# A change to a kernel

A Trainium2 kernel in Tile for eight cores. Each change is traced through the code before it is run; then its result is given, and at the end why.

## The inputs

From the reference program:

~~~python
D_MODEL = 1024
BATCH = 1
SEQ = 512
DEPTH = 2
CHUNK = 64
Q_BLOCK = 128
N_BUCKETS = 32
MAX_DISTANCE = 128
EPS = 1e-6
A_HEADS = D_MODEL // 256
A_QK_DIM = 64
A_V_DIM = 2 * A_QK_DIM
A_WIDTH = A_HEADS * A_V_DIM
CONV_CH = D_MODEL // 2
CONV_WIDTH = 31
EVEN_IN = 3 * A_WIDTH + 2 * CONV_CH
GLA_HEADS = 4
GLA_KEY = D_MODEL // 2
GLA_VAL = D_MODEL
GLA_DK = GLA_KEY // GLA_HEADS
GLA_DV = GLA_VAL // GLA_HEADS
GATE_RANK = 16
GATE_TAU = 16.0
ODD_IN = 2 * GLA_KEY + 2 * GLA_VAL + GATE_RANK
PEER_HEADS = 8
N_KEYS = 128
N_EXPERTS = N_KEYS * N_KEYS
PEER_TOPK = 16
PEER_KEY_DIM = 256
PEER_HALF = PEER_KEY_DIM // 2
TOKEN_BLOCK = 128
kernel_name = "hybrid_diffattn_conformer_gla_peer"
_drawn_inputs = setup_float32
def setup_float32(seed: int = 0) -> dict:
    key = jax.random.key(0)
    ks = iter(jax.random.split(key, 32))
    f32 = jnp.float32
    n_even = (DEPTH + 1) // 2
    n_odd = DEPTH // 2
    def nrm(shape, scale):
        return jax.random.normal(next(ks), shape, f32) * scale
    def gain(shape):
        return 1.0 + nrm(shape, 0.02)
    return {
        "x": nrm((BATCH, SEQ, D_MODEL), 1.0),
        "rel_bias": nrm((N_BUCKETS, A_HEADS), 0.1),
        "ln_mix": gain((DEPTH, D_MODEL)),
        "ln_ffn": gain((DEPTH, D_MODEL)),
        "even_w_in": nrm((n_even, D_MODEL, EVEN_IN), D_MODEL ** -0.5),
        "lam_q1": nrm((n_even, A_QK_DIM), 0.1),
        "lam_k1": nrm((n_even, A_QK_DIM), 0.1),
        "lam_q2": nrm((n_even, A_QK_DIM), 0.1),
        "lam_k2": nrm((n_even, A_QK_DIM), 0.1),
        "subln_g": gain((n_even, A_V_DIM)),
        "conv_w": nrm((n_even, CONV_WIDTH, CONV_CH), CONV_WIDTH ** -0.5),
        "conv_b": nrm((n_even, CONV_CH), 0.02),
        "conv_ln_g": gain((n_even, CONV_CH)),
        "conv_ln_b": nrm((n_even, CONV_CH), 0.02),
        "even_w_out": nrm((n_even, A_WIDTH + CONV_CH, D_MODEL), (A_WIDTH + CONV_CH) ** -0.5),
        "odd_w_in": nrm((n_odd, D_MODEL, ODD_IN), D_MODEL ** -0.5),
        "w_gate2": nrm((n_odd, GATE_RANK, GLA_KEY), GATE_RANK ** -0.5),
        "b_gate2": nrm((n_odd, GLA_KEY), 0.1),
        "gla_norm_g": gain((n_odd, GLA_DV)),
        "odd_w_out": nrm((n_odd, GLA_VAL, D_MODEL), GLA_VAL ** -0.5),
        "peer_w_query": nrm((DEPTH, D_MODEL, PEER_HEADS * PEER_KEY_DIM), D_MODEL ** -0.5),
        "peer_sub_keys": nrm((DEPTH, PEER_HEADS, 2, N_KEYS, PEER_HALF), PEER_HALF ** -0.5),
        "peer_u": nrm((DEPTH, N_EXPERTS, D_MODEL), D_MODEL ** -0.5),
        "peer_v": nrm((DEPTH, N_EXPERTS, D_MODEL), 0.25),
        "ln_final": gain((D_MODEL,)),
    }
def setup_float32(seed=0):
    import zlib
    import numpy as np
    out = dict(_drawn_inputs(seed))
    spreads = {}
    factors = {'lam_q1': 63.302,
     'conv_ln_g': 2.825,
     'conv_ln_b': 3.035,
     'gla_norm_g': 14.551,
     'ln_final': 8.117,
     'ln_ffn': 3.034,
     'subln_g': 2.951}
    for name, (base, spread) in spreads.items():
        noise = np.random.default_rng([zlib.crc32(name.encode()), seed]).standard_normal(out[name].shape)
        drawn = base * np.exp(spread * noise) if base else spread * noise
        out[name] = __import__('jax').numpy.asarray(drawn.astype(out[name].dtype))
    for name, factor in factors.items():
        out[name] = (out[name] * factor).astype(out[name].dtype)
    return out
def setup_inputs():
    return {k: jnp.asarray(v).astype(jnp.bfloat16) for k, v in setup_float32(0).items()}
~~~

## The kernel

This version passes the check below. Parts that the changes do not touch are left out, as marked.

~~~python
import math
import numpy as np
from concourse import bass, mybir
F32 = mybir.dt.float32
F16 = mybir.dt.float16
BF16 = mybir.dt.bfloat16
I32 = mybir.dt.int32
ACT = mybir.ActivationFunctionType
OP = mybir.AluOpType
AX = mybir.AxisListType
RG = [list(range(8))]
C8 = ("core_a", "core_b", "hbm")
C4 = ("core_a", "core_b")
NG = 2
T = 512
GT = T // NG
D = 1024
# ... lines 18 to 28 left out
def _bucket(rel):
    nb, me = 16, 8
    ret = np.where(rel > 0, nb, 0)
    n = np.abs(rel)
    nf = np.maximum(n, 1).astype(np.float32)
    large = me + (np.log(nf / np.float32(me)) / np.float32(math.log(16.0)) * np.float32(nb - me)).astype(np.int32)
    large = np.minimum(large, nb - 1)
    return ret + np.where(n < me, n, large)
# ... lines 37 to 39 left out
        self.pe, self.dve, self.act, self.lat, self.at = pe, dve, act, lat, at
class _Stream:
    def __init__(self, gen, after=(), t0=0.0, prio=0.0):
        self.gen, self.t0, self.prio = gen, t0, prio
        self.after = [a if isinstance(a, tuple) else (a, 0.0) for a in after]
# ... lines 45 to 47 left out
class _Clock(dict):
    def dma(self, nbytes):
        self["dma"] = max(self["dma"], self["now"] + 1.0) + max(nbytes / 345e3, 0.36)
        return self["dma"] + 1.0
def _weave(streams, clk):
    streams = sorted(streams, key=lambda s: s.prio)
    while True:
        best = []
        for s in streams:
            if s.done or any(not a.done for a, _ in s.after):
                continue
            if not s.started:
                s.started = True
                s.ready = max([s.t0] + [a.ready + lag for a, lag in s.after])
                s.cost = next(s.gen)
            c = s.cost
            start = max(s.ready, c.at)
            for r in ("pe", "dve", "act"):
                if getattr(c, r):
                    start = max(start, clk[r])
                    break
            best.append((start, s))
# ... lines 70 to 72 left out
        lo = min(b[0] for b in best)
        start, s = next(b for b in best if b[0] <= lo + 0.25)
        c = s.cost
        t = clk["now"] = start
        if c.pe:
            t = clk["pe"] = max(t, clk["pe"]) + c.pe
        e = t
        for r in ("dve", "act"):
            w = getattr(c, r)
            if w:
                clk[r] = max(t, clk[r]) + w
                e = max(e, clk[r])
# ... lines 85 to 89 left out
C = _Step
def kernel(tc, ins, outs):
    nc = tc.nc
    V, S, P, G, SY = nc.vector, nc.scalar, nc.tensor, nc.gpsimd, nc.sync
    ET = mybir.EngineType
    clk = _Clock(pe=0.0, dve=0.0, act=0.0, dma=0.0, now=0.0)
    AT = {}
    pid = SY.partition_id()
    p64 = SY.snap(pid * 64)
    p128 = SY.snap(pid * 128)
    hd = SY.snap((pid // 2) * 128)
    from contextlib import ExitStack
    with ExitStack() as es:
# ... lines 103 to 109 stand in the diff
        es.enter_context(tc.manual_schedule(engines={ET.PE, ET.Activation, ET.DVE, ET.SP}))
        def coll(out_ap, in_ap, stream, **kw):
            with tc.collective(replica_groups=RG, shared_outs=[out_ap], sems=1, stream=stream) as cc:
                (recv,) = cc.sems
                n = cc.remote_dma_broadcast_einops(out_ap, in_ap, remote_sem=recv, **kw)
                cc.wait_inc(recv, n, acquire=[out_ap])
        def bmm(ps):
# ... lines 117 to 119 left out
        def const(arr, dt, name, pool=cst, tag=None):
            t = pool.tile(list(arr.shape), dt, name=name, **({"tag": tag} if tag else {}))
            d = nc.inline_tensor(np.ascontiguousarray(arr), name=name + "_c")
            SY.dma_start(t[:], d[:])
            return t
        eye = np.eye(128, dtype=np.float32)
        x_nat = one.tile([128, 4, D], BF16, name="x_nat", tag="t8")
        xv = ins["x"][0].rearrange("(t p) d -> p t d", p=128)
        SY.dma_start(x_nat[:, 0:2, :], xv[:, 0:2, :])
        AT["x0"] = clk.dma(2 ** 19)
        w_in = ins["even_w_in"][0].rearrange("(k p) c -> p k c", p=128)
        wa0 = one.tile([128, 8, 384], BF16, name="wa0", tag="wab")
        gp = one.tile([81, 128], F16, name="gp")
        gpb = gp[:].bitcast(BF16)
        V.memset(gp[:], 0.0)
        id16 = const(eye.astype(np.float16), F16, "id16")
        cvw = ins["conv_w"][0]
        SY.dma_start(gpb[0:16, :], ins["ln_mix"].rearrange("l (k p) -> (l k) p", p=128))
        SY.dma_start(gpb[64:79, :], cvw[0:30, :].rearrange("(k o) c -> k (o c)", o=2))
        SY.dma_start(gpb[79:80, 0:64], cvw[30:31, :])
# ... lines 140 to 145 stand in the diff
                         ins[n][0].rearrange("(r c) -> r c", c=64).unsqueeze(1).broadcast_to([8, 2, 64]))
# ... lines 147 to 167 stand in the diff
        g_ffn = [gn[:, 16:24], gn[:, 24:32]]
        g_fin = gn[:, 32:40]
        g_sub = gn[:, 40:41]
        g_gla = gn[:, 41:43]
        lngh = gn[:, 43:51]
# ... lines 173 to 179 stand in the diff
        ones16 = cst.tile([128, 128], BF16, name="ones16")
        V.memset(ones16[:], 1.0)
        onesc = cst.tile([128, 128], F16, name="onesc")
        V.memset(onesc[:], 1.0 / 1024.0)
        onescb = cst.tile([128, 128], BF16, name="onescb")
        V.memset(onescb[:], 1.0 / 1024.0)
        qT = one.tile([128, T], F16, name="qT", tag="qT")
# ... lines 187 to 192 left out
        wg2 = cst.tile([32, 128], BF16, name="wg2")
        V.memset(wg2[:], 0.0)
        za = one.tile([32, GT], F16, name="za")
        V.memset(za[:], 1.0)
        V.tensor_copy(idb[:], id16[:])
        wo0 = one.tile([128, 8, D], BF16, name="wo0", tag="wo")
        nlam = cst.tile([128, 1], F32, name="nlam")
        bt = cst.tile([128, 512], F16, name="bt")
        diag = one.tile([128, 16, 128], BF16, name="diag", tag="sxy")
        hT = [one.tile([128, 8, GT], F16, name=f"hT{g}", tag=f"ag{g}") for g in range(NG)]
        XT = [one.tile([128, 8, 32], F32, name=f"XT{g}") for g in range(NG)]
        state = one.tile([128, 128], F32, name="state")
        iota4 = cst.tile([128, 128, 4], F16, name="iota4")
        iotn = cst.tile([128, 128], I32, name="iotn")
        tri_t = cst.tile([128, 128], F16, name="tri")
        cind_t = cst.tile([128, 2], F16, name="cind")
        skT = one.tile([128, 16, 128], BF16, name="skT")
        WQ, VT, UT, WB, WO1 = [None], [None], [None], [None], [None]
        RA, XN, AG, RQ, JF, GR, CO, RV = ([None] * NG for _ in range(8))
        def rsqrt(x, y, a, b):
            w = x.shape[-1] / 960.0
            st = C(dve=0.07 + w, lat=0.1)
            yield st
            V.tensor_scalar(a.bitcast(I32), x.bitcast(I32), 1, None, OP.logical_shift_right)
            yield st
            V.tensor_scalar(y.bitcast(I32), a.bitcast(I32), -1.0, float(0x5F3759DF), OP.mult, OP.add)
            for _ in range(2):
                yield st
                V.tensor_tensor(b, y, x, OP.mult)
                yield st
                V.scalar_tensor_tensor(b, b, -0.5, y, OP.mult, OP.mult)
                yield st
                V.scalar_tensor_tensor(y, b, 1.5, y, OP.add, OP.mult)
        ss0 = cst.tile([128, 4], F32, name="ss0")
        r0t = [cst.tile([128, 3, 2], F32, name=f"r0t{g}") for g in range(NG)]
        def rsq_act(y, ps, scale):
            S.activation(y, ps, ACT.Ln, scale=scale, bias=epst[0:ps.shape[0], :])
            S.activation(y, y, ACT.Exp, scale=-0.5)
        LNEXP = "natural_log_exp_and_others"
        def st_vec():
            yield C(pe=0.1, dve=0.2, at=AT["gp"])
            tp = ptp.tile([128, 8, 128], BF16, name="tpg", tag="tp")
            P.transpose(tp[:, 0, 0:81], gpb[:, :], idb[0:81, 0:81])
            V.tensor_copy(gn[:], tp[:, 0, 0:81])
            yield C()
# ... lines 238 to 245 stand in the diff
            V.tensor_scalar_mul(gn[:, 43:59], gn[:, 43:59], 0.5)
            lamp = one.tile([128, 2, 64], F32, name="lamp", tag="bo0")
            V.tensor_tensor(lamp[:], lamt[:, 0:4:2, :], lamt[:, 1:4:2, :], OP.mult)
            lams = cst.tile([128, 2], F32, name="lams")
            V.tensor_reduce(lams[:], lamp[:], AX.X, OP.add)
            lame = cst.tile([128, 2], F32, name="lame")
# ... lines 252 to 264 stand in the diff
            V.tensor_scalar(s, s, 1.0 / D, EPS, OP.mult, OP.add)
            yield from rsqrt(s, r[:, 0, :], r[:, 1, :], r[:, 2, :])
            for j in range(2):
                yield C(dve=0.4)
                tt = 2 * g + j
                xs = two.tile([128, D], F16, name="xs", tag="ohA")
                V.tensor_scalar(xs[:], x_nat[:, tt, :], r[:, 0, j:j + 1], None, OP.mult)
                yield C(pe=0.8, dve=0.0 if j else 0.6, act=0.9 if j else 0.0, lat=0.2)
                tp = ptp.tile([128, 8, 128], F16, name="tpx", tag="tp")
                for k in range(8):
                    P.transpose(tp[:, k, :], xs[:, k * 128:(k + 1) * 128], id16[:])
                if j:
                    S.copy(hT[g][:, :, j * 128:j * 128 + 128], tp[:])
# ... lines 278 to 286 stand in the diff
                P.matmul(fps[:, 0:hi - lo], rbb[:], oh_t[:, lo:hi], start=True, stop=True)
                S.copy(frow[:, lo:hi], fps[:, 0:hi - lo])
# ... lines 289 to 317 stand in the diff
            c0 = g * GT
            yield C(pe=1.05, dve=0.33, act=0.26)
            ps = bmm("a")
            for k in range(8):
                P.matmul(ps[:, 0:256], wa[:, k, 0:128], h[:, k, :], start=k == 0, stop=k == 7)
            V.tensor_scalar_mul(qT[0:64, c0:c0 + GT], ps[0:64, 0:256], 0.125)
            S.copy(kT[0:64, c0:c0 + GT], ps[64:128, 0:256])
            yield C(pe=1.05, dve=0.8, act=0.3)
            ps = bmm("a")
            for k in range(8):
                P.matmul(ps[:, 0:256], wa[:, k, 128:256], h[:, k, :], start=k == 0, stop=k == 7)
            th = one.tile([64, GT], F32, name="th", tag="gt")
            S.activation(th[:], ps[64:128, 0:256], ACT.Tanh, scale=0.5)
            V.tensor_scalar(th[:], th[:], 0.5, 0.5, OP.mult, OP.add)
            V.tensor_tensor(ub[0:64, 30 + c0:30 + c0 + GT], ps[0:64, 0:256], th[:], OP.mult)
            V.tensor_copy(ub[64:128, 29 + c0:29 + c0 + GT], ub[0:64, 30 + c0:30 + c0 + GT])
            yield C(pe=1.05, act=0.3)
            ps = bmm("a")
            for j in range(2):
                for k in range(8):
                    P.matmul(ps[:, j * 128:(j + 1) * 128], h[:, k, j * 128:(j + 1) * 128], wa[:, k, 256:384],
                             start=k == 0, stop=k == 7)
            S.copy(vv[:, 2 * g:2 * g + 2, :], ps[:, 0:256].rearrange("p (j c) -> p j c", j=2))
        SA = [one.tile([128, 8, 64], F16, name=f"sndA{g}", tag=f"snd{g}") for g in range(NG)]
        def st_ac(g):
            c0 = g * GT
            yield C(pe=2.1, act=0.4)
            ps = bmm("a")
# ... lines 346 to 351 stand in the diff
            w = nk / 960.0
            yield C(pe=0.4, dve=0.07 + w, lat=0.1)
# ... lines 354 to 363 stand in the diff
            rz = two.tile([128, 1], F32, name="rz")
            V.reciprocal(rz[:], zz[:])
            V.tensor_scalar(pe[:, 0:nk], pe[:, 0:nk], rz[:], None, OP.mult)
            yield C(pe=0.1 * (j + 1), act=0.1 + w, lat=0.1)
# ... lines 368 to 374 stand in the diff
            for b in range(j + 1):
                P.matmul(po[:, 0:128], vv[:, b, :], pT[:, b, :], start=b == 0, stop=b == j)
            S.copy(SA[g][:, jl * 4:jl * 4 + 4, 0:32], po[:, 0:128].rearrange("p (s t) -> p s t", t=32))
        def st_ax(g):
            yield C(lat=3.0)
            rcv = one.tile([128, 8, 64], F16, name=f"rcvA{g}", tag=f"rcvA{g}")
            RA[g] = rcv
            coll(rcv[:], SA[g][:], f"g{g}", rearrange="R p S c -> S p R c")
        def rs_tiles(g, n):
            t = [one.tile([128, n], F32, name=f"rs{k}{g}_{n}", tag=f"rs{k}{g}_{n}") for k in range(4)]
            return [u[:] for u in t]
        def norm(g, gn_, out_dt, act=True):
            x = XT[g]
            if act:
                S.preload_act_table_set(LNEXP)
            yield C(act=0.3, dve=0.35)
            sq = one.tile([128, 8, 32], BF16, name=f"nsq{g}", tag=f"sq{g}")
            S.activation(sq[:], x[:], ACT.Square)
            xg = one.tile([128, 8, 32], F32, name=f"nxg{g}", tag=f"xg{g}")
            V.tensor_tensor(xg[:], x[:], gn_.unsqueeze(2).broadcast_to([128, 8, 32]), OP.mult)
            m, y, a, b = rs_tiles(g, 32)
            if act:
                yield C(pe=0.22, act=0.3, lat=0.5)
            else:
                yield C(pe=0.22, dve=0.1, lat=0.3)
            ps = bsm(g, "n")
            for k in range(8):
                P.matmul(ps[:, 0:32], ones16[:], sq[:, k, :], start=k == 0, stop=k == 7)
            if act:
                rsq_act(y, ps[:, 0:32], 1.0 / D)
            else:
                V.tensor_scalar(m, ps[:, 0:32], 1.0 / D, EPS, OP.mult, OP.add)
                yield from rsqrt(m, y, a, b)
            yield C(dve=0.34, lat=0.1)
            xn = one.tile([128, 8, 32], out_dt, name=f"xn{g}", tag=f"xn{g}")
            V.tensor_tensor(xn[:], xg[:], y.unsqueeze(1).broadcast_to([128, 8, 32]), OP.mult)
            XN[g] = xn
        def gather(g, kmajor=False):
            ag = one.tile([128, 8, 8, 32], F16, name=f"ag{g}", tag=f"ag{g}")
            AG[g] = ag
            xn = XN[g]
# ... lines 416 to 428 left out
        def st_b1(g):
# ... lines 430 to 442 left out
            yield from rsqrt(m, y, a, b)
            yield C(dve=0.26, lat=0.1)
            ca = one.tile([128, 4, 32], F16, name=f"bca{g}", tag=f"bca{g}")
            V.scalar_tensor_tensor(ca[:].rearrange("p h t -> p (h t)"), ov, g_sub, y, OP.mult, OP.mult)
            CA[g] = ca
        CA, CC = [None] * NG, [None] * NG
        def st_b2(g):
# ... lines 450 to 453 left out
            for k in range(8):
                P.matmul(pm[:, 0:32], onesc[:], rcv[:, k, 32:64], start=k == 0, stop=k == 7)
# ... lines 456 to 462 left out
            S.activation(csq[:], cen[:], ACT.Square)
            yield C(pe=0.13, dve=0.1, lat=0.3)
            pv = bsm(g, "b")
            for k in range(8):
                P.matmul(pv[:, 0:32], onescb[:], csq[:, k, :], start=k == 0, stop=k == 7)
            m, y, a, b = rs_tiles(g, 32)
            V.tensor_scalar_add(m, pv[:, 0:32], EPS)
            yield C(dve=0.34)
            V.tensor_tensor(cen[:], cen[:], lngh.unsqueeze(2).broadcast_to([128, 8, 32]), OP.mult)
            yield from rsqrt(m, y, a, b)
            yield C(dve=0.34, lat=0.1)
            V.tensor_tensor(cen[:], cen[:], y.unsqueeze(1).broadcast_to([128, 8, 32]), OP.mult)
            yield C(dve=0.34, lat=0.1)
            V.tensor_tensor(cen[:], cen[:], lnbh.unsqueeze(2).broadcast_to([128, 8, 32]), OP.add)
            yield C(act=0.3, lat=0.1)
            tn = one.tile([128, 8, 32], F32, name=f"ctn{g}", tag=f"xg{g}")
            S.activation(tn[:], cen[:], ACT.Tanh)
            yield C(dve=0.4, lat=0.1)
            cc = one.tile([128, 4, 32], F16, name=f"bcc{g}", tag=f"bcc{g}")
            for i in range(2):
                q = slice(64 * i, 64 * i + 64)
                V.scalar_tensor_tensor(cc[q, :, :], tn[q, i:8:2, :], 1.0, cen[q, i:8:2, :], OP.add, OP.mult)
# ... lines 485 to 539 stand in the diff
            xn = XN[g]
            q = one.tile([128, 16, 32], F16, name=f"rq{g}", tag="kT" if g else "qT")
            RQ[g] = q
            for h in range(2):
# ... lines 544 to 550 stand in the diff
            q = RQ[g]
            yield C(pe=0.45, dve=0.6, lat=0.1)
            sc = bsm(g, "sc")
            for h in range(8):
                for p in range(2):
                    s = (h % 2) * 2 + p
                    P.matmul(sc[32 * (h // 2):32 * (h // 2) + 32, s * 128:(s + 1) * 128], q[:, 2 * h + p, :],
                             skT[:, 2 * h + p, :], start=True, stop=True)
            sxy = one.tile([128, 2, 4, 128], F32, name="sxy", tag="sxy")
            sx = sxy[:, 0]
# ... lines 561 to 563 left out
            sy = sxy[:, 1]
# ... lines 565 to 575 left out
            yield from top16([v16[:, s // 2, s % 2, :] for s in range(4)], [sx[:, s, :] for s in range(4)],
# ... lines 577 to 582 left out
            def grid(src, dst):
                o = 0
                for a, n, b in SEG:
                    V.tensor_tensor(dst[:, :, o:o + n * b].rearrange("p h (a b) -> p h a b", b=b),
                                    src[:, :, 0, a:a + n].unsqueeze(3).broadcast_to([128, 2, n, b]),
                                    src[:, :, 1, 0:b].unsqueeze(2).broadcast_to([128, 2, n, b]), OP.add)
# ... lines 589 to 607 left out
            V.tensor_scalar(ctmp[:], e[:], -1.0, 1.0, OP.mult, OP.add)
            V.reciprocal(ctmp[:], ctmp[:])
            V.scalar_tensor_tensor(e[:], e[:], 1.0, ctmp[:], OP.add, OP.mult)
            for h in hs:
                V.scalar_tensor_tensor(e[:, h, :], cand[:, h, :], c16[:, h, 15:16], e[:, h, :], OP.is_ge, OP.mult)
            yield C(dve=0.6)
            z = one.tile([128, 2], F32, name="z")
            V.scalar_tensor_tensor(code[:], e[:], 1000.0, code[:], OP.mult, OP.add)
            V.tensor_tensor(ctmp[:], e[:], e[:], OP.mult)
            V.tensor_reduce(z[:], ctmp[:], AX.X, OP.add)
            m16 = one.tile([128, 32], F32, name="m16")
            yield from top16([m16[:, h * 16:h * 16 + 16] for h in hs], [code[:, h, :] for h in hs],
# ... lines 620 to 626 left out
            V.tensor_scalar(rzb[:], rz[:].unsqueeze(2).broadcast_to([128, 2, 16]), 1e-6, None, OP.mult)
# ... lines 628 to 640 left out
            V.tensor_tensor(gu[:], gu[:], gu[:], OP.mult)
            V.tensor_tensor(jf[:, 2, :], gu[:], zT[:], OP.mult)
        def st_rg(g):
            jf = JF[g]
            def tb(i, lo, n):
                return jf[:, i, lo * 4:(lo + n) * 4].rearrange("p (b t) -> p b t", t=4).unsqueeze(2).broadcast_to([128, n, 128, 4])
            gs = one.tile([128, 8, 16, 32], F16, name="gs", tag="t8")
# ... lines 648 to 654 stand in the diff
                V.tensor_tensor(B[:], B[:], tb(2, b0, 2), OP.mult)
                yield C(pe=0.9, act=0.96, lat=-0.96)
                for b in range(2):
                    pg = bsm(g, "g")
                    for t in range(4):
                        P.matmul(pg[:, t * 128:(t + 1) * 128], B[:, b, :, t], A[:, b, :, t], start=True, stop=True)
                    t0 = (b0 + b) * 4
                    S.copy(gs[:, :, :, t0:t0 + 4].rearrange("p s i t -> p t (s i)"), pg[:].rearrange("p (t c) -> p t c", t=4))
            yield C(lat=4.5)
            gr = one.tile([128, 8, 16, 32], F16, name=f"gr{g}", tag=f"gr{g}")
            GR[g] = gr
            coll(gr[:].rearrange("p r i t -> p r (i t)"), gs[:].rearrange("p r i t -> p r (i t)"), f"g{g}",
                 rearrange="R p S c -> S p R c")
        def st_u(g):
            ut, ag = UT[0], AG[g]
            co = one.tile([128, 16, GT], F16, name=f"co{g}", tag=f"co{g}")
            CO[g] = co
            for i0 in range(0, 16, 2):
                ps = bmm("u")
                for i in range(2):
                    yield C(pe=1.05, act=0.48 if i else 0.0, lat=-0.48 if i else 0.0)
                    for k in range(8):
# ... lines 677 to 700 stand in the diff
            coll(rcv[:].rearrange("p r k t -> p r (k t)"), snd[:].rearrange("p r k t -> p r (k t)"), f"g{g}",
                 rearrange="R p S c -> S p R c")
        def reduce(g):
            yield C(pe=1.05, dve=0.34, lat=0.2)
            rcv = RV[g]
            ps = bsm(g, "r")
            for r in range(8):
                P.matmul(ps[:, 0:256], id16[:], rcv[:, r, :, :].rearrange("p k t -> p (k t)"), start=r == 0, stop=r == 7)
            V.tensor_tensor(XT[g][:], ps[:, 0:256].rearrange("p (k t) -> p k t", t=32), XT[g][:], OP.add)
        def st_lg():
            yield C()
            clk.dma(2 ** 21)
            w2 = ins["odd_w_in"][0].rearrange("(k p) c -> p k c", p=128)
            wb = one.tile([128, 8, 528], BF16, name="wb", tag="wab")
            WB[0] = wb
            SY.dma_start(wb[:, :, 0:128], w2[:, :, bass.ds(hd, 128)])
            SY.dma_start(wb[:, :, 128:256], w2[:, :, bass.ds(512 + hd, 128)])
            SY.dma_start(wb[:, :, 256:384], w2[:, :, bass.ds(1024 + p128, 128)])
            SY.dma_start(wb[:, :, 384:512], w2[:, :, bass.ds(2048 + p128, 128)])
            SY.dma_start(wb[:, :, 512:528], w2[:, :, 3072:3088])
            SY.dma_start(wg2[0:16, :], ins["w_gate2"][0])
            SY.dma_start(wg2[16:17, :], ins["b_gate2"][:, :])
            tri = np.zeros((128, 128), np.float32)
            cind = np.zeros((128, 2), np.float32)
# ... lines 725 to 728 left out
            for t, arr, n in ((tri_t, tri, "tri"), (cind_t, cind, "cind")):
                d = nc.inline_tensor(arr.astype(np.float16), name=n + "_c")
                SY.dma_start(t[:], d[:])
        def st_lw():
            yield C()
            clk.dma(2 ** 21)
            wo1 = one.tile([128, 8, D], BF16, name="wo1", tag="wo")
            WO1[0] = wo1
            SY.dma_start(wo1[:], ins["odd_w_out"][0].rearrange("(k p) c -> p k c", p=128))
        def st_c1(g):
            yield from reduce(g)
            yield from norm(g, g_mix[1], F16, g == 0)
# ... lines 741 to 743 left out
        def st_g(g):
# ... lines 745 to 814 left out
            snd = one.tile([128, 8, 48], F32, name=f"sndG{g}", tag=f"snd{g}")
# ... lines 816 to 821 left out
            P.matmul(pss[:, 0:256], ones16[:], osq[:], start=True, stop=True)
            V.tensor_copy(snd[:, :, 16:48], pss[:, 0:256].rearrange("p (s t) -> p s t", t=32))
            rcv = one.tile([128, 8, 48], F32, name=f"rcvG{g}", tag=f"rcvA{g}")
            RG_[g] = rcv
            coll(rcv[:], snd[:], f"g{g}", rearrange="R p S c -> S p R c")
        def st_h(g):
# ... lines 828 to 832 left out
            V.tensor_tensor(m.rearrange("p (h t) -> p h t", t=32), ssv[:, 0:8:2, :], ssv[:, 1:8:2, :], OP.add)
            yield C(dve=0.2, lat=0.1)
            V.tensor_scalar(m, m, 1.0 / 256, EPS, OP.mult, OP.add)
            yield from rsqrt(m, y, a, b)
            yield C(dve=0.5, lat=0.1)
            cat = one.tile([128, 8, 32], F16, name=f"hcat{g}", tag=f"sq{g}")
            for i in range(2):
                V.scalar_tensor_tensor(cat[:, i:8:2, :], og[:, i:8:2, :], g_gla[:, i:i + 1],
                                       y.rearrange("p (h t) -> p h t", t=32), OP.mult, OP.mult)
            yield from w_out(g, WO1[0], [cat[:, i, :] for i in range(8)])
            yield from norm(g, g_ffn[1], F16, g == 0)
            yield C(lat=0.2)
            gather(g)
        YA = [None] * NG
        def st_f(g):
            yield from reduce(g)
            yield from norm(g, g_fin, F16)
            y = XN[g]
            yield C(pe=0.9, act=0.9)
            tp = ptp.tile([128, 8, 128], F16, name="tpy", tag="tp")
            for k in range(8):
                P.transpose(tp[0:32, k, :], y[:, k, :], id16[:])
            yo = two.tile([32, D], BF16, name="yo", tag="ohA")
            S.copy(yo[:], tp[0:32, :, :].rearrange("p k d -> p (k d)"))
            ya = one.tile([32, 8, D], BF16, name=f"ya{g}", tag="wo" if g else "utq")
            coll(ya[:], yo[:], f"g{g}", repeat="R t d -> S t R d")
            SY.dma_start(outs[0][0, g * GT:(g + 1) * GT, :].rearrange("(r t) d -> t r d", t=32), ya[:])
        def K(gen, *after, t0=0.0, prio=0.0):
            s = _Stream(gen, after, t0, prio)
            streams.append(s)
# ... lines 863 to 870 stand in the diff
        own = K(st_own(), bias, ap[1], prio=2)
        late = K(st_late(), bias, ap[1], prio=2)
        ax = [K(st_ax(g), *as_[g], ac[g]) for g in range(2)]
# ... lines 874 to 901 stand in the diff
        _weave(streams, clk)
~~~

## The check

Each version is built for the chip and then run in the instruction-level simulator with its race detector on. The run must end, and the outputs must be finite and agree with the reference within bounds. A version can fail by a data race, a semaphore race, a deadlock, NaN or inf, wrong values, a read of memory that it has not written, or a refusal by the build. The simulator fills memory that was never written with NaN and refuses most reads of bytes that still belong to an earlier tile. Tile gives a tile its slot at its first write; tiles of one tag take their slots in the order in which the code first writes them, while other ready work may be reordered; a deadlock over slots is found when the kernel is built.

## Change 1, to the kernel above

~~~diff
--- before.py
+++ after.py
@@ -103,7 +103,6 @@
         cst = es.enter_context(tc.tile_pool(name="cst", bufs=1))
         one = es.enter_context(tc.tile_pool(name="one", bufs=1))
         two = es.enter_context(tc.tile_pool(name="two", bufs=2))
-        stg = es.enter_context(tc.tile_pool(name="stg", bufs=3))
         pmm = es.enter_context(tc.tile_pool(name="pmm", bufs=2, space=bass.MemoryType.PSUM))
         ptp = es.enter_context(tc.tile_pool(name="ptp", bufs=2, space=bass.MemoryType.PSUM))
         psm = es.enter_context(tc.tile_pool(name="psm", bufs=2, space=bass.MemoryType.PSUM))
@@ -140,6 +139,11 @@
         SY.dma_start(gpb[80:81, :].rearrange("r (i c) -> r i c", i=2), ins["conv_b"][0:1, :].unsqueeze(1).broadcast_to([1, 2, 64]))
         SY.dma_start(x_nat[:, 2:4, :], xv[:, 2:4, :])
         AT["x1"] = clk.dma(2 ** 19) + 1.0
+        oh = np.zeros((32, 640), np.float32)
+        oh[_bucket(np.arange(640) - 511), np.arange(640)] = 1.0
+        rb = cst.tile([32, 1], BF16, name="rb")
+        SY.dma_start(rb[:], ins["rel_bias"][:, :])
+        oh_t = const(oh.astype(np.float16), F16, "oh", two, "ohB2")
         for n in ("conv_ln_g", "conv_ln_b"):
             r0 = 43 if n == "conv_ln_g" else 51
             SY.dma_start(gpb[r0:r0 + 8, :].rearrange("r (i c) -> r i c", i=2),
@@ -147,21 +151,19 @@
         SY.dma_start(gpb[16:32, :], ins["ln_ffn"].rearrange("l (k p) -> (l k) p", p=128))
         for r0, src, n in ((32, ins["ln_final"][:], 8), (40, ins["subln_g"][0], 1), (41, ins["gla_norm_g"][0], 2)):
             SY.dma_start(gpb[r0:r0 + n, :], src.rearrange("(k p) -> k p", p=128))
-        AT["gp"] = 8.0
+        AT["gp"] = 7.5
+        AT["rb"] = 6.0
         SY.dma_start(wa0[:, :, 0:64], w_in[:, :, bass.ds(p64, 64)])
         SY.dma_start(wa0[:, :, 64:128], w_in[:, :, bass.ds(512 + p64, 64)])
         SY.dma_start(wa0[:, :, 128:192], w_in[:, :, bass.ds(1536 + p64, 64)])
         SY.dma_start(wa0[:, :, 192:256], w_in[:, :, bass.ds(2048 + p64, 64)])
         SY.dma_start(wa0[:, :, 256:384], w_in[:, :, bass.ds(1024 + hd, 128)])
-        clk["dma"] = 12.0
         AT["wa"] = 13.0
         i2 = const(np.tile(np.concatenate([np.eye(64), np.eye(64)], 0), (1, 2)).astype(np.float16), F16, "i2")
-        oh = np.zeros((32, 640), np.float32)
-        oh[_bucket(np.arange(640) - 511), np.arange(640)] = 1.0
-        oh_t = const(oh.astype(np.float16), F16, "oh", one, "gr0")
-        rb = cst.tile([32, 1], BF16, name="rb")
-        SY.dma_start(rb[:], ins["rel_bias"][:, :])
         wa = one.tile([128, 8, 384], F16, name="wa", tag="co0")
+        xo = one.tile([32, 2, D], BF16, name="xo", tag="gr0")
+        for g in range(NG):
+            SY.dma_start(xo[:, g, :], ins["x"][0, bass.ds(SY.snap(pid * 32 + g * GT), 32), :])
         clk["dma"] = 13.5
         gn = cst.tile([128, 81], F32, name="gn")
         g_mix = [gn[:, 0:8], gn[:, 8:16]]
@@ -173,7 +175,6 @@
         lnbh = gn[:, 51:59]
         cbf = gn[:, 80:81]
         lamt = cst.tile([128, 4, 64], BF16, name="lamt")
-        xo = []
         idb = cst.tile([128, 128], BF16, name="idb")
         epst = cst.tile([128, 1], F32, name="epst")
         V.memset(epst[:], EPS)
@@ -238,8 +239,11 @@
             G.tensor_tensor(diag[:], i2[:].unsqueeze(1).broadcast_to([128, 16, 128]),
                             gn[:, 64:80].unsqueeze(2).broadcast_to([128, 16, 128]), OP.mult)
             for k in range(8):
-                yield C(act=0.36, at=AT["wa"])
-                S.activation(wa[:, k, :], wa0[:, k, :], ACT.Copy, scale=g_mix[0][:, k:k + 1])
+                yield C(act=0.5 * (k % 2), dve=0.0 if k % 2 else 0.25, at=AT["wa"])
+                if k % 2:
+                    S.activation(wa[:, k, :], wa0[:, k, :], ACT.Copy, scale=g_mix[0][:, k:k + 1])
+                else:
+                    V.tensor_scalar(wa[:, k, :], wa0[:, k, :], g_mix[0][:, k:k + 1], None, OP.mult)
         def st_late():
             yield C(dve=1.0, act=0.2)
             V.tensor_scalar_mul(gn[:, 40:41], gn[:, 40:41], 1.0 - (0.8 - 0.6))
@@ -252,13 +256,17 @@
             S.activation(lame[:], lams[:], ACT.Exp)
             V.tensor_tensor(nlam[:], lame[:, 1:2], lame[:, 0:1], OP.subtract)
             V.tensor_scalar_add(nlam[:], nlam[:], -(0.8 - 0.6))
+        junks = one.tile([128, 4, D], BF16, name="junks", tag="co1")
         def st_m(g):
-            yield C(act=1.1, dve=1.2, at=AT[f"x{g}"])
-            junk = two.tile([128, D], BF16, name="junk", tag="ohA")
-            S.activation(junk[:], x_nat[:, 2 * g, :], ACT.Square, accum_out=ss0[:, 2 * g:2 * g + 1])
-            junk = two.tile([128, D], BF16, name="junk", tag="ohA")
-            V.tensor_tensor_reduce(junk[:], x_nat[:, 2 * g + 1, :], x_nat[:, 2 * g + 1, :], 1.0, 0.0, OP.mult, OP.add,
-                                   accum_out=ss0[:, 2 * g + 1:2 * g + 2])
+            yield C(act=1.1 + g, dve=1.2 * (1 - g), at=AT[f"x{g}"])
+            for j in range(2):
+                tt = 2 * g + j
+                junk = junks[:, tt, :]
+                if tt == 1:
+                    V.tensor_tensor_reduce(junk, x_nat[:, tt, :], x_nat[:, tt, :], 1.0, 0.0, OP.mult, OP.add,
+                                           accum_out=ss0[:, tt:tt + 1])
+                else:
+                    S.activation(junk, x_nat[:, tt, :], ACT.Square, accum_out=ss0[:, tt:tt + 1])
             s = ss0[:, 2 * g:2 * g + 2]
             r = r0t[g]
             yield C(dve=0.1, lat=0.1)
@@ -278,9 +286,10 @@
                 else:
                     V.tensor_copy(hT[g][:, :, j * 128:j * 128 + 128], tp[:])
         def st_bias():
-            yield C(pe=0.6, act=0.8)
+            yield C(act=0.2, at=AT["rb"])
             rbb = cst.tile([32, 128], F16, name="rbb")
             S.copy(rbb[:], rb[:].broadcast_to([32, 128]))
+            yield C(pe=0.6, act=0.7)
             frow = one.tile([128, 640], F16, name="frow", tag="gr1")
             for i, (lo, hi) in enumerate(((0, 512), (512, 640))):
                 fps = bsm(i, "f")
@@ -289,29 +298,23 @@
             skew = nc.dram_tensor("skew", [129 * 641], F16)
             SY.dma_start(skew[0:128 * 641].rearrange("(p n) -> p n", n=641)[:, 0:640], frow[:])
             SY.dma_start(bt[:], skew[0:128 * 640].rearrange("(p n) -> p n", n=640)[:, 127:639])
-            SY.dma_start(wo0[:], ins["even_w_out"][0].rearrange("(k p) c -> p k c", p=128))
-            clk.dma(2 ** 21)
-            yield C()
-            for g in range(NG):
-                xg = one.tile([32, D], BF16, name=f"xo{g}", tag="ohB" if g else "xo0")
-                SY.dma_start(xg[:], ins["x"][0, bass.ds(SY.snap(pid * 32 + g * GT), 32), :])
-                xo.append(xg)
+            load_u0()
             for i, k in enumerate(["lam_q1", "lam_k1", "lam_q2", "lam_k2"]):
                 SY.dma_start(lamt[:, i, :], ins[k][0:1, :].broadcast_to([128, 64]))
-            load_wq(0)
+            SY.dma_start(wo0[:], ins["even_w_out"][0].rearrange("(k p) c -> p k c", p=128))
+            clk.dma(2 ** 21 + 2 ** 19)
             for t, arr in ((iota4, np.broadcast_to(np.arange(128, dtype=np.float16)[None, :, None], (128, 128, 4))),
                            (iotn, np.broadcast_to(np.arange(128, dtype=np.int32)[None, :], (128, 128)))):
                 d = nc.inline_tensor(np.ascontiguousarray(arr), name=("ia" if t is iota4 else "ib") + "_c")
                 SY.dma_start(t[:], d[:])
-            clk.dma(2 ** 18)
-            yield C(dve=0.1, lat=4)
+            yield C(dve=0.1, at=18)
             V.memset(bt[0:64, 448:512], -60000.0)
         def st_own():
             for g in range(NG):
                 yield C(pe=0.3, act=0.4)
                 tp = ptp.tile([128, 8, 128], BF16, name="tpo", tag="tp")
                 for k in range(8):
-                    P.transpose(tp[:, k, 0:32], xo[g][:, k * 128:(k + 1) * 128], idb[0:32, 0:32])
+                    P.transpose(tp[:, k, 0:32], xo[:, g, k * 128:(k + 1) * 128], idb[0:32, 0:32])
                 S.copy(XT[g][:], tp[:, :, 0:32])
         def st_ap(g):
             h = hT[g]
@@ -346,6 +349,7 @@
             for kk in range(16):
                 P.matmul(ps[:, 0:256], diag[:, kk, :], ub[:, c0 + 2 * kk:c0 + 2 * kk + GT], start=kk == 0, stop=kk == 15)
             S.activation(SA[g][:, :, 32:64], ps[:, 0:256].rearrange("p (s t) -> p s t", t=32), ACT.Identity, bias=cbf)
+        PP = [one.tile([128, 4, 512], F16, name="pp", tag="sndV")]
         def st_as(g, jl):
             j = 2 * g + jl
             nk = 128 * (j + 1)
@@ -354,10 +358,11 @@
             ps = bsm(jl, "s")
             P.matmul(ps[:, 0:nk], qT[:, j * 128:(j + 1) * 128], kT[:, 0:nk], start=True, stop=False)
             P.matmul(ps[:, 0:nk], id16[:], bt[:, 512 - nk:512], start=False, stop=True)
+            pp = PP[0][:, 2 * jl:2 * jl + 2, :]
             nm = two.tile([128, 1], F32, name="nm")
             V.tensor_reduce(nm[:], ps[:, 0:nk], AX.X, OP.max, negate=True)
             yield C(act=0.1 + w, lat=0.1)
-            pe = two.tile([128, 512], F16, name="pe")
+            pe = pp[:, 0, :]
             zz = two.tile([128, 1], F32, name="zz")
             S.activation(pe[:, 0:nk], ps[:, 0:nk], ACT.Exp, bias=nm[:], accum_out=zz[:])
             yield C(dve=0.35, lat=0.1)
@@ -368,7 +373,7 @@
             tp = ptp.tile([128, 4, 128], F16, name="tpp", tag="tp")
             for b in range(j + 1):
                 P.transpose(tp[:, b, :], pe[:, b * 128:(b + 1) * 128], id16[:])
-            pT = two.tile([128, 4, 128], F16, name="pT")
+            pT = pp[:, 1, :].rearrange("p (b q) -> p b q", b=4)
             S.copy(pT[:, 0:j + 1, :], tp[:, 0:j + 1, :])
             yield C(pe=0.1 * (j + 1), act=0.2)
             po = bsm(jl, "o")
@@ -485,55 +490,72 @@
             CC[g] = cc
         def st_b3(g):
             yield from w_out(g, wo0, [CA[g][:, i, :] for i in range(4)] + [CC[g][:, i, :] for i in range(4)])
-            yield from norm(g, g_ffn[0], F16)
+            yield from norm(g, g_ffn[0], F16, False)
             yield C(lat=0.2)
             gather(g)
         SEG = ((0, 1, 16), (1, 1, 8), (2, 2, 5), (4, 4, 3), (8, 8, 1))
         NCAND = sum(n * b for _, n, b in SEG)
-        def load_wq(l, ks=range(4)):
+        def load_wq(l, ks=range(8)):
             wv = ins["peer_w_query"][l].rearrange("(k p) c -> p k c", p=128)
             if ks[0] == 0:
                 WQ[0] = []
             for k in ks:
-                wq = one.tile([128, 2, 2048], BF16, name="wq", tag=f"wv{k}")
-                SY.dma_start(wq[:], wv[:, 2 * k:2 * k + 2, :])
-                AT["wq"] = clk.dma(2 ** 20)
+                wq = one.tile([128, 2048], BF16, name="wq", tag=f"wv{k}")
+                SY.dma_start(wq[:], wv[:, k, :])
                 WQ[0].append(wq)
-        def st_ut(l):
-            uts = one.tile([128, 8, 2048], BF16, name="ut", tag="utq")
-            UT[0] = uts
-            src = [(ins["peer_sub_keys"][l, 4 * b:4 * b + 4].rearrange("h s n d -> n (h s) d"), skT[:, b * 8:b * 8 + 8, :])
-                   for b in range(2)]
-            src += [(ins["peer_u"][l, i * 128:(i + 1) * 128, :].rearrange("n (k d) -> n k d", k=8),
-                     uts[:, :, i * 128:(i + 1) * 128]) for i in range(16)]
-            st = []
-            def load(i):
-                u = stg.tile([128, 8, 128], BF16, name="ust")
-                SY.dma_start(u[:], src[i][0])
-                st.append((u, clk.dma(2 ** 18)))
+                AT["wq"] = clk.dma(2 ** 19)
+        SRC, SK = [None] * 16, [None]
+        def load_u(l, i0, n, tag):
+            u = one.tile([128, n, D], BF16, name="ust", tag=tag)
+            for i in range(0, n, 2):
+                SY.dma_start(u[:, i:i + 2, :], ins["peer_u"][l, (i0 + i) * 128:(i0 + i + 2) * 128, :].rearrange("(i p) d -> p i d", p=128))
+                a = clk.dma(2 ** 19)
+                for j in range(i, i + 2):
+                    SRC[i0 + j] = (u[:, j, :], a)
+        def load_sk(l):
+            sk = one.tile([128, 16, 128], BF16, name="sk")
+            SY.dma_start(sk[:], ins["peer_sub_keys"][l].rearrange("h s n d -> n (h s) d"))
+            SK[0] = (sk, clk.dma(2 ** 20))
+        def load_u0():
+            for i in range(8):
+                load_u(0, 2 * i, 2, f"wv{i}")
+            load_sk(0)
+        def st_load1(part):
             yield C()
-            for i in range(3):
-                load(i)
-            for i in range(18):
-                dve = clk["act"] > clk["dve"] + 1.0
-                yield C(pe=0.6, act=0.0 if dve else 0.9, dve=0.6 if dve else 0.0, lat=-0.6, at=st[i][1])
-                tp = ptp.tile([128, 8, 128], BF16, name="tpu", tag="tp")
-                for k in range(8):
-                    P.transpose(tp[:, k, :], st[i][0][:, k, :], idb[:])
-                if dve:
-                    V.tensor_copy(src[i][1], tp[:])
-                else:
-                    S.copy(src[i][1], tp[:])
-                if i + 3 < 18:
-                    load(i + 3)
+            if part == 0:
+                load_sk(1)
+            load_u(1, 4 * part, 4, "co0" if part % 2 else "t8")
+        def transposes(dst, src, at):
+            dve = clk["act"] > clk["dve"] + 1.0
+            yield C(pe=0.6, act=0.0 if dve else 0.9, dve=0.6 if dve else 0.0, lat=-0.6, at=at)
+            tp = ptp.tile([128, 8, 128], BF16, name="tpu", tag="tp")
+            for k in range(8):
+                P.transpose(tp[:, k, :], src[:, k * 128:(k + 1) * 128], idb[:])
+            if dve:
+                V.tensor_copy(dst, tp[:])
+            else:
+                S.copy(dst, tp[:])
+        def st_ut(l, lo=0, hi=16):
+            if lo == 0:
+                UT[0] = one.tile([128, 8, 2048], BF16, name="ut", tag="utq")
+            for i in range(lo, hi):
+                yield from transposes(UT[0][:, :, i * 128:(i + 1) * 128], *SRC[i])
+        def st_sk():
+            for b in range(2):
+                sk, at = SK[0]
+                yield from transposes(skT[:, b * 8:b * 8 + 8, :], sk[:, b * 8:b * 8 + 8, :].rearrange("p s d -> p (s d)"), at)
+        def st_lq(l):
+            yield C()
+            load_wq(l)
         def st_lv(l):
             yield C()
             pv = ins["peer_v"][l].rearrange("(i p) c -> p i c", p=128)
             VT[0] = []
-            for k in range(4):
-                v = one.tile([128, 16, 256], BF16, name="vt", tag=f"wv{k}")
-                SY.dma_start(v[:], pv[:, :, k * 256:(k + 1) * 256])
-                VT[0].append((v, clk.dma(2 ** 20)))
+            for k in range(8):
+                v = one.tile([128, 8, 256], BF16, name="vt", tag=f"wv{k}")
+                h = k % 2
+                SY.dma_start(v[:], pv[:, 8 * h:8 * h + 8, (k // 2) * 256:(k // 2) * 256 + 256])
+                VT[0].append((v, clk.dma(2 ** 19)))
         def st_rq(g):
             pq = bsm(g, "q")
             wq = WQ[0]
@@ -544,7 +566,7 @@
                 yield C(pe=1.75, act=0.3, lat=0.1, at=AT["wq"])
                 for c in range(8 * h, 8 * h + 8):
                     for k in range(8):
-                        P.matmul(pq[:, c * 32:(c + 1) * 32], wq[k // 2][:, k % 2, c * 128:(c + 1) * 128], xn[:, k, :],
+                        P.matmul(pq[:, c * 32:(c + 1) * 32], wq[k][:, c * 128:(c + 1) * 128], xn[:, k, :],
                                  start=k == 0, stop=k == 7)
                 S.copy(q[:, 8 * h:8 * h + 8, :], pq[:, 256 * h:256 * h + 256].rearrange("p (c t) -> p c t", t=32))
         def st_rs(g):
@@ -648,7 +670,7 @@
             for b0 in range(0, 8, 2):
                 yield C(dve=1.8, lat=0.2)
                 A = two.tile([128, 2, 128, 4], F16, name="ohA", tag="ohA")
-                B = one.tile([128, 2, 128, 4], F16, name="ohB", tag="ohB")
+                B = two.tile([128, 2, 128, 4], F16, name="ohB", tag="ohB2")
                 io = iota4[:].unsqueeze(1).broadcast_to([128, 2, 128, 4])
                 V.tensor_tensor(A[:], io, tb(0, b0, 2), OP.is_equal)
                 V.tensor_tensor(B[:], io, tb(1, b0, 2), OP.is_equal)
@@ -677,24 +699,26 @@
                         P.matmul(ps[:, i * 256:(i + 1) * 256], ut[:, k, (i0 + i) * 128:(i0 + i + 1) * 128], ag[:, :, k, :],
                                  start=k == 0, stop=k == 7)
                 S.activation(co[:, i0:i0 + 2, :], ps[:].rearrange("p (i t) -> p i t", i=2), ACT.Gelu_apprx_tanh)
+        def st_gate(g):
+            co, gr = CO[g], GR[g]
+            for i in range(0, 16, 2):
+                yield C(dve=0.6)
+                cv = co[:, i:i + 2, :].rearrange("p i (r t) -> p i r t", t=32)
+                V.tensor_tensor(cv, cv, gr[:, :, i:i + 2, :].rearrange("p r i t -> p i r t"), OP.mult)
         def st_v(g, nxt=None):
-            co, gr = CO[g], GR[g]
-            for i in range(0, 16, 4):
-                yield C(dve=1.1)
-                cv = co[:, i:i + 4, :].rearrange("p i (r t) -> p i r t", t=32)
-                V.tensor_tensor(cv, cv, gr[:, :, i:i + 4, :].rearrange("p r i t -> p i r t"), OP.mult)
-            snd = one.tile([128, 8, 8, 32], F16, name="sndV", tag="sxy")
+            co = CO[g]
+            snd = one.tile([128, 8, 8, 32], F16, name="sndV", tag="sndV")
             for k0 in range(0, 8, 2):
                 ps = bmm("v")
                 for kk in range(2):
                     for h in range(2):
-                        yield C(pe=1.05, at=VT[0][k0 // 2][1])
+                        yield C(pe=1.05, at=VT[0][k0 + h][1])
                         for i in range(8 * h, 8 * h + 8):
-                            P.matmul(ps[:, kk * 256:(kk + 1) * 256], VT[0][k0 // 2][0][:, i, kk * 128:(kk + 1) * 128], co[:, i, :],
+                            P.matmul(ps[:, kk * 256:(kk + 1) * 256], VT[0][k0 + h][0][:, i - 8 * h, kk * 128:(kk + 1) * 128], co[:, i, :],
                                      start=i == 0, stop=i == 15)
                 S.copy(snd[:, :, k0:k0 + 2, :].rearrange("p s k t -> p k s t"), ps[:].rearrange("p (k s t) -> p k s t", k=2, t=32))
                 if nxt is not None:
-                    load_wq(nxt, [k0 // 2])
+                    load_wq(nxt, [k0, k0 + 1])
             yield C(lat=4.0)
             rcv = one.tile([128, 8, 8, 32], F16, name=f"rcvV{g}", tag=f"gr{g}")
             RV[g] = rcv
@@ -863,8 +887,8 @@
             return s
         streams = []
         m = [K(st_m(0), prio=0.1), K(st_m(1), prio=0.3)]
-        vec = K(st_vec())
-        bias = K(st_bias(), vec, t0=13.5, prio=0.2)
+        vec = K(st_vec(), prio=0.25)
+        bias = K(st_bias(), prio=0.2)
         ap = [K(st_ap(g), m[g], vec, prio=0.4 + g) for g in range(2)]
         as_ = [[K(st_as(g, jl), *ap[:g + 1], bias, t0=17, prio=0.5 + g) for jl in range(2)] for g in range(2)]
         ac = [K(st_ac(g), *ap[:g + 1], t0=14, prio=0.6 + g) for g in range(2)]
@@ -874,28 +898,38 @@
         b1 = [K(st_b1(g), ax[g], late, own, prio=2 + g) for g in range(2)]
         b2 = [K(st_b2(g), ax[g], late, own, prio=2 + g) for g in range(2)]
         b3 = [K(st_b3(g), b1[g], b2[g], prio=2 + g) for g in range(2)]
-        ut = K(st_ut(0), bias, ac[1], *as_[1], prio=5)
+        ut = K(st_ut(0), bias, prio=5)
+        sk = K(st_sk(), bias, prio=5)
+        lq = K(st_lq(0), ut, prio=0)
         vprev = []
         for l in range(2):
-            rq = [K(st_rq(g), b3[g], ut, prio=4) for g in range(2)]
-            rs = [K(st_rs(0), rq[0], *vprev, prio=5)]
+            rq = [K(st_rq(g), b3[g], lq, prio=4) for g in range(2)]
+            rs = [K(st_rs(0), rq[0], sk, prio=5)]
             rg = [K(st_rg(0), rs[0], prio=5)]
-            rs.append(K(st_rs(1), rq[1], rs[0], *vprev, prio=6))
+            rs.append(K(st_rs(1), rq[1], rs[0], prio=6))
             rg.append(K(st_rg(1), rs[1], rg[0], prio=6))
             lv = K(st_lv(l), rq[0], rq[1], prio=4)
             u = [K(st_u(g), (b3[g], 3.0), ut, prio=8 + g) for g in range(2)]
             if l == 0:
                 lg = K(st_lg(), ap[0], ap[1], lv, prio=4)
                 lw = K(st_lw(), b3[0], b3[1], lg, prio=4)
-            v = [K(st_v(0), u[0], rg[0], lv, rs[1], prio=7)]
-            v.append(K(st_v(1, 1 if l == 0 else None), u[1], rg[1], v[0], prio=7.5))
+            gate = [K(st_gate(g), u[g], rg[g], prio=5.5 + g) for g in range(2)]
+            v = [K(st_v(0), gate[0], lv, prio=7)]
+            v.append(K(st_v(1, 1 if l == 0 else None), gate[1], v[0], prio=7.5))
             if l == 0:
-                ut = K(st_ut(1), u[0], u[1], rs[0], rs[1], rg[1], prio=10)
+                ld = [K(st_load1(0), (rg[1], 4.0), rs[1], prio=4)]
+                ld.append(K(st_load1(1), v[0], ld[0], prio=4))
+                uts = []
+                for i in range(4):
+                    uts.append(K(st_ut(1, 4 * i, 4 * i + 4), u[0], u[1], ld[i], *uts[-1:], prio=10))
+                    if i < 2:
+                        ld.append(K(st_load1(i + 2), uts[i], ld[i + 1], prio=4))
+                sk = K(st_sk(), ld[0], rs[0], rs[1], prio=9)
+                ut, lq = uts[3], v[1]
                 c1 = [K(st_c1(g), v[g], prio=2 + g) for g in range(2)]
                 gg0 = K(st_g(0), c1[0], lg, prio=2)
                 gg = [gg0, K(st_g(1), c1[1], gg0, prio=3)]
                 b3 = [K(st_h(g), gg[g], lw, prio=2 + g) for g in range(2)]
-                vprev = v
             else:
                 for g in range(2):
                     K(st_f(g), v[g], prio=2 + g)
~~~

### Trace

1. Hunks in order.
 - Pool `stg` (3 slots of 2 KiB) goes.
 - `oh_t` and `rb` load earlier; `oh_t` sits in pool `two`, tag `ohB2`.
 - `xo` becomes one [32,2,1024] BF16 tile in `gr0`, loaded in the preamble.
 - The scaling of `wa` alternates ACT and DVE.
 - The junk outputs become `junks`, tag `co1`.
 - `st_bias` loses its dependency on `vec`, loads `load_u0()` and moves `wo0`.
 - `st_as` puts `pe` and `pT` into a single shared tile `PP`, tag `sndV`.
 - The first `ffn` norm uses the DVE rsqrt.
 - `wq` and `vt` become eight 4 KiB tiles `wv0..7`; peer_u is staged through `wv*`, then `t8`/`co0`; sub-keys through `sk`.
 - `B` gets two slots; gating leaves `st_v` for `st_gate`; `sndV` leaves tag `sxy`. The stream graph changes.

2. Space. Removed per partition: `stg` 6 KiB, `pe` 2, `pT` 2, `ohB` 2, `xo0` 2, that is 14 KiB. Added: `ohB2` 4, `sk` 16×128×2 = 4, `sndV` 4×512×2 = 4, that is 12 KiB. `wv` stays at 32 KiB. `junks` is 8 KiB in `co1` (16×256×2 = 8 KiB); a layer-1 `u` of 4×1024×2 = 8 KiB matches `t8` and `co0`; `xo` is 4 KiB in the 8 KiB of `gr0`. The total shrinks by 2 KiB.

3. Early part. `rb` and `oh_t` are loaded before `S.copy(rbb...)` and the matmuls. `id16`, `idb` and `onesc` are written before the streams. Does `st_bias` need anything from `vec`? It reads `rb`, `oh_t`, `frow` and `skew`, none of it from `gn`. The `wa` step on DVE takes a BF16 SBUF input and an F32 [128,1] pointer scalar, which the Trainium skill allows. `junks` is never read, and its four slices are disjoint. In `st_m`, only tt = 1 goes to DVE; `ss0[:, 0:4]` is fully written.

4. `xo` shares `gr0` with `gr`. `st_own` reads `xo[:, g, k*128:...]`; the first later `gr0` tile is filled by the collective of `st_rg(0)`, downstream of `b1`, which waits for `own`. No stale reader remains.

5. `PP`. Could `as_[1][0]` overwrite `pe` before `as_[0][0]` transposes it? Both use `PP[0][:, 0:2, :]`, and no stream dependency lies between them, so Tile keeps only the emission order. That order comes from `_weave`. A stream's first step takes PE 0.4 and then DVE; its second (Exp into `pe`) follows about 1 µs later; its fourth (the transposes) about 1.5 µs after its start. `as_[0]` needs `ap[0]` and `bias`; `as_[1]` needs `ap[1]` too. `ap` steps cost 1.05 of PE each, start after the `wa` scaling and interleave, so `ap[1]` closes about a microsecond after `ap[0]`.

6. Running that: `as_[0]` jl 0 and jl 1 take PE for 0.8 at time S; then the last `ap[1]` step (1.05) or `ac[0]` (2.1) takes it. `as_[1][0]` starts no sooner than about S+1.8 and writes `pe` about S+2.8. `as_[0][0]` is ready for its transposes near S+1.5, and on a PE tie its priority 0.5 beats 1.5. Even with both available at S, `as_[1][0]`'s Exp comes near S+1.8 against S+1.5, a thin margin. `pT` is written later still by `as_[1]` (step four) and read by `as_[0]` in step five. So the emitted order appears correct, and Tile's WAR tracking on the tile then holds it. Lines 70–72 and 85–89 of the weave are left out, so this rests on the printed costs.

7. `wv*` life. `load_u0` writes wv0..7 as u tiles; tile i holds rows 2i and 2i+1 in `SRC`. `lq` depends on `ut`, so `wq` k is emitted after all transposes. `lv` follows both `rq`. In `st_v(1, 1)`, k0 = 0 reads VT 0 and 1, then `load_wq(1, [0, 1])` resets `WQ` and reuses wv0 and wv1; k0 = 6 does 6 and 7. Every SP load waits only on PE reads emitted earlier. `v[0]` is finished before `v[1]`, so no other reader is left.

8. Indices. vt k holds half k%2 of the experts' row blocks and columns (k//2)·256. For k0 = 2, h = 1, kk = 1: tile 3, blocks 8..15 as `i - 8*h` = 0..7, columns 256+128, that is output chunk 3. Last: k0 = 6, h = 1: tile 7, columns 768. `wq[k][:, c*128:...]` with `xn[:, k, :]` has the right contraction. For u: `SRC[i0+j]` is rows (i0+j)·128, transposed to `UT[:, :, i*128:...]`. `sk` b = 1 takes (h s) 8..15, matching `skT[:, 2*h+p, :]`.

9. Layer-1 staging. Parts 0 and 2 go to `t8`, 1 and 3 to `co0`. `ld[0]` follows `rg[1]`, so `t8` waits for the send of `gs`; `ld[1]` follows `v[0]`, the last reader of `co0`. `ld[2]` follows `uts[0]`, `ld[3]` follows `uts[1]`; `ld[i]` exists for each i when named. `UT[0]` is replaced after `u[0]` and `u[1]`. `SRC` is overwritten only after `ut`, through `lq` and `rq`.

10. Could layer-1 `gs` be emitted before `uts[0]` or `uts[2]` has read `t8`? That would put an ACT copy ahead of the transposes it waits for. No explicit edge forbids it, but `rg` of layer 1 follows `reduce`, GLA, two collectives, `w_out`, `gather`, `rq` and `rs`, tens of microseconds, while 16 transposes of at most 0.9 fill idle gaps. `co` of layer 1 has the edge: `u` waits for `uts[3]`.

11. `skT`: the new `st_sk` waits for `rs[0]` and `rs[1]`; layer-1 `rs` waits for it. Dropping `vprev` is consistent with `sndV` leaving `sxy`. `st_gate` needs `u[g]` and `rg[g]`; `v` needs the gate; `rcvV` reuses `gr{g}` only after the gate's reads. `snd` of v(1) waits for v(0)'s send through the slot. `bmm` is held across yields by at most `u[1]` and `v[0]`, matching `pmm` bufs=2; both accumulate in complete groups.

12. Forecast: the riskiest access is the shared `PP`, closed by the weave's priority order and costs; next is `t8` in layer 1, closed by the long chain before `rg`. No certain fault was met; a pass is expected, with a remainder for wrong values or a slot deadlock.

Verdict before the run: it passes the check (chance of passing: 77 in 100).

### Result

The version passed the check.

## Why change 1 passed

A near version deadlocked:

~~~text
concourse.bass_interp.DeadlockException: Deadlock detected!
Tile junk_256 (needed by I-257, InstActivation from kernel.py::268) is waiting for a slot of tag 'wv2' of pool 'one' (bufs=1); all of that tag's slots are held by ust_222.
Tile wq_793 (needed by I-794, InstDMACopy from kernel.py::503) is waiting for a slot of tag 'wv0' of pool 'one' (bufs=1); all of that tag's slots are held by ust_218.
If the tiles on a line above must be live at the same time, raise bufs= for their tag or give some of them another tag.
Core 0, ins I-259, InstActivation from kernel.py::268 deadlocked waiting for instruction I-257, InstActivation from kernel.py::268 to start in instruction I-259
[cut]
~~~

From that version to this one:

~~~diff
--- before.py
+++ after.py
@@ -257,14 +257,15 @@
             V.tensor_tensor(nlam[:], lame[:, 1:2], lame[:, 0:1], OP.subtract)
             V.tensor_scalar_add(nlam[:], nlam[:], -(0.8 - 0.6))
+        junks = one.tile([128, 4, D], BF16, name="junks", tag="co1")
         def st_m(g):
             yield C(act=1.1 + g, dve=1.2 * (1 - g), at=AT[f"x{g}"])
             for j in range(2):
                 tt = 2 * g + j
-                junk = one.tile([128, D], BF16, name="junk", tag=f"wv{tt}")
+                junk = junks[:, tt, :]
                 if tt == 1:
-                    V.tensor_tensor_reduce(junk[:], x_nat[:, tt, :], x_nat[:, tt, :], 1.0, 0.0, OP.mult, OP.add,
+                    V.tensor_tensor_reduce(junk, x_nat[:, tt, :], x_nat[:, tt, :], 1.0, 0.0, OP.mult, OP.add,
                                            accum_out=ss0[:, tt:tt + 1])
                 else:
-                    S.activation(junk[:], x_nat[:, tt, :], ACT.Square, accum_out=ss0[:, tt:tt + 1])
+                    S.activation(junk, x_nat[:, tt, :], ACT.Square, accum_out=ss0[:, tt:tt + 1])
             s = ss0[:, 2 * g:2 * g + 2]
             r = r0t[g]
~~~

The riskiest place is the scratch output of `st_m` beside the new early loads. `load_u0()` now runs inside `st_bias` and first-writes `ust` tiles in wv0 to wv7, one slot each. `bias` no longer waits for `vec` and has priority 0.2, between `m[0]` (0.1) and `m[1]` (0.3), so those loads can be emitted before the squares of `st_m(1)`.

In the near version the junk outputs used `tag=f"wv{tt}"`. The message shows `junk_256` waiting for the wv2 slot held by `ust_222`. That ust is released only by the layer-0 transposes. These are later in the fixed engine order, likely behind the waiting Square: `I-259` on the same kernel line waits for `I-257`. The `wq_793` line is likely a consequence, since wv0's ust is never released either.

Here `junks = one.tile([128, 4, D], BF16, name="junks", tag="co1")` gives all four squares one tile with disjoint slices `junks[:, tt, :]`. The next tile of co1 in the printed code is `co` of `st_u(1)`, which depends on `b3[1]` and so on the squares of `st_m(1)` through `hT`. Its write follows them in every order the streams allow, and no slot wait can turn back. The rule comes from the message and the stated slot behaviour: a bufs=1 tag passes on only when its holder's last access has run.

On a chip. No chip run of this version is shown, and a pass in the simulator leaves that open.

The trace in hindsight. The forecast was right, but the place that the near version broke got only "`junks` is never read, and its four slices are disjoint" (step 3) and a size (step 2); who next takes co1, and the wv tags beside `load_u0`, were not tested for the squares. Step 7 covers wv reuse by `wq` and `vt` soundly. Step 9 holds, "`v[0]`, the last reader of `co0`" included. Step 11 names too few holders of `bmm`: `u[0]` and `u[1]` have no edge between them and can be open together as well, and `v[1]` and `st_g` (`ps2`) hold one across yields too, which is still two tiles at most. Steps 5, 6 and 10 rest on timing estimates, partly on left-out weave lines; the pass settles the slot and order doubts for this build's schedule. Step 2 recounts: 14 KiB removed, 12 added.

To carry over. When loads move earlier into bufs=1 tags, check every other tile of those tags, scratch outputs included: one that is first-written after the load and before the load's last reader in emitted order deadlocks if that reader depends on the waiting write or sits behind it in a fixed engine order.
